# A change to a kernel

A Trainium2 kernel in raw Bass. Each change is traced through the code before it is run; then its result is given, and at the end why.

## The inputs

From the reference program:

~~~python
D_MODEL = 1024
BATCH = 1
SEQ = 512
DEPTH = 2
N_META = 16
POOL_WIDTH = D_MODEL // 2
POOL_WINDOWS = (2, 4, 8, 16)
POOL_GROUPS = len(POOL_WINDOWS)
POOL_GROUP_DIM = POOL_WIDTH // POOL_GROUPS
N_HEADS = 8
QK_NOPE_DIM = 64
QK_ROPE_DIM = 32
QK_HEAD_DIM = QK_NOPE_DIM + QK_ROPE_DIM
V_HEAD_DIM = 64
MLA_WIDTH = N_HEADS * V_HEAD_DIM
KV_LORA_RANK = 256
Q_LORA_RANK = 768
ROPE_THETA = 10000.0
NORM_EPS = 1e-6
Q_BLOCK = 128
MASK_VALUE = -1e30
IN_SPLITS = (POOL_WIDTH, POOL_WIDTH, Q_LORA_RANK, KV_LORA_RANK, QK_ROPE_DIM, MLA_WIDTH, D_MODEL, D_MODEL)
D_IN = sum(IN_SPLITS)
IN_SPLIT_POINTS = tuple(int(v) for v in np.cumsum(IN_SPLITS)[:-1])
DEPTH_2 = 1
N_ATTN_HEADS = 8
SUB_HEAD_DIM = 64
V_HEAD_DIM_2 = 2 * SUB_HEAD_DIM
ATTN_WIDTH = N_ATTN_HEADS * V_HEAD_DIM_2
LAMBDA_BASE = 0.8
LAMBDA_AMP = 0.6
LAMBDA_RATE = 0.3
LRU_WIDTH = 1024
LRU_BLOCKS = 8
LRU_BLOCK_DIM = LRU_WIDTH // LRU_BLOCKS
CONV_WIDTH = 4
CONV_PAD_LEFT = (CONV_WIDTH - 1) // 2
LRU_C = 8.0
def setup_inputs(seed=0):
    out = dict(first_inputs(seed))
    for name, value in second_inputs(seed + 1).items():
        if name != "x":
            out[name + "_2"] = value
    return out
def setup_inputs(seed=0):
    import zlib
    import numpy as np
    out = dict(_drawn_inputs(seed))
    spreads = {}
    factors = {'norm_gain': 3.384,
     'pool_scale': 7.432,
     'q_a_norm_gain': 8.0,
     'kv_a_norm_gain': 8.0,
     'q_norm_gain': 8.0,
     'k_norm_gain': 8.0,
     'b_gates_2': 47.126,
     'q_norm_gain_2': 24.272,
     'k_norm_gain_2': 12.934,
     'attn_subln_gain_2': 109.695,
     'lru_ba_2': 200.0,
     'lru_bi_2': 200.0,
     'norm2_gain_2': 9.779,
     'b_group_router_2': 34.634,
     'b_expert_router_2': 44.8,
     'norm1_gain_2': 3.254,
     'lambda_q1_2': 6.163,
     'lambda_k1_2': 5.797,
     'lambda_k2_2': 5.626,
     'conv_w_2': 27.728,
     'conv_b_2': 64.0,
     'lru_wa_2': 45.512,
     'lru_wi_2': 43.408,
     'lru_lambda_2': 41.824,
     'w_lru_o_2': 8.0}
    for name, (base, spread) in spreads.items():
        noise = np.random.default_rng([zlib.crc32(name.encode()), seed]).standard_normal(out[name].shape)
        drawn = base * np.exp(spread * noise) if base else spread * noise
        out[name] = __import__('jax').numpy.asarray(drawn.astype(out[name].dtype))
    for name, factor in factors.items():
        out[name] = (out[name] * factor).astype(out[name].dtype)
    return out
~~~

## The kernel

This version passes the check below. Parts that the changes do not touch are left out, as marked.

~~~python
import math
from contextlib import ExitStack
import numpy as np
import concourse.bass as bass
from concourse import mybir
from concourse.alu_op_type import AluOpType as ALU
F32 = mybir.dt.float32
I32 = mybir.dt.int32
F32R = mybir.dt.float32r
U32 = mybir.dt.uint32
ACT = mybir.ActivationFunctionType
AX = mybir.AxisListType
P = 128
D = 1024
DC = D // P
SEQ = 512
META = 16
T = META + SEQ
HALF = T // 2
LAYERS = 2
HEADS = 8
NOPE, ROPE, VD = 64, 32, 64
QK = NOPE + ROPE
QR, KVR = 768, 256
QC, KC = QR // P, KVR // P
POOLW = 512
PG = POOLW // P
# ... lines 28 to 33 left out
C_U, C_Z, C_Q, C_ROPE, C_ZM, C_GP, C_GM = 0, 512, 1024, 2048, 2080, 2592, 3616
R_L, R_A, R_B, R_R, R_S, R_X, R_M, R_W, R_P, R_Q, R_WT, R_END = (
# ... lines 36 to 41 left out
LOW = 2 * SLOT_F
ACCS = 4
# ... lines 44 to 56 left out
S = SEQ
QT = S // P
# ... lines 59 to 103 left out
class Counts:
# ... lines 105 to 107 left out
        self.slots = {}
        self.inside = None
        self.layer, self.before = None, {}
    def mark(self, sem, label=None, by=1):
        if self.layer == 0:
            self.before.setdefault(sem.name, self.value.get(sem.name, 0))
        self.value[sem.name] = self.value.get(sem.name, 0) + by
        if label is not None:
            assert (sem.name, label, self.layer) not in self.marks, label
# ... lines 117 to 136 left out
    def at(self, sem, label, back=0):
        if self.known is None:
            return 1
        marks = self.known.marks
        if self.layer is not None and back and self.layer == 0:
            return self.known.before[sem.name]
        if self.layer is not None and (sem.name, label, self.layer) in marks:
            return marks[sem.name, label, self.layer - back][1]
        key = (sem.name, label, None)
        loop, v = marks[key if key in marks else (sem.name, label, LAYERS - 1)]
        return self._value(sem.name, loop, v, back)
# ... lines 148 to 150 left out
        slots = self.known.slots
        return next(slots[label, x] for x in (self.layer, None, LAYERS - 1) if (label, x) in slots)
# ... lines 153 to 156 left out
def program(nc, a, out, known=None, debug=None):
    n = Counts(known)
    mark, at, now = n.mark, n.at, n.now
    with ExitStack() as ctx:
# ... lines 161 to 168 left out
        ring, ring_split = sb_split("ring", [P, LOW + DC * T])
# ... lines 170 to 176 left out
        qk, qk_split = sb_split("qk", [P, 2 * HEADS, T])
# ... lines 178 to 232 left out
        vflat = v_split[:, :, :].rearrange("p c t -> p (c t)")
        cn_up, cn_low = [work_split[:, c, :] for c in range(QC + KC)], [latent_split[:, c, :] for c in range(QC + KC)]
        flat_of = lambda x: x[:, :, :].rearrange("p c t -> p (c t)")
# ... lines 236 to 251 left out
        h2_low = [ring_split[:, LOW + c * T:LOW + c * T + S] for c in range(DC)]
        h2_up = [h_split[:, c, 0:S] for c in range(DC)]
# ... lines 254 to 258 left out
        q2, k2 = qk[:, 0:DC, 0:S], qk[:, DC:, 0:S]
        workf = work[:, :, :].rearrange("p c t -> p (c t)")
        v2 = workf[:, 0:QT * D].rearrange("p (j n) -> p j n", j=QT)
        merged = work[:, :, 0:S]
        lru_x = latent
        gelu = [zp[:, c, 0:S] if c < PG else o[:, c - PG, 0:S] for c in range(DC)]
        tmp = [v[:, i, :] for i in range(NT)]
        probs2 = [[gate[:, c, 0:S] for c in range(2)], [krope[:, c, 0:S] for c in range(2)],
                  [v[:, c, :] for c in range(2)]]
        padf = upad[:, :, :].rearrange("p c t -> p (c t)")
        probsT2 = [padf[:, i * S:(i + 1) * S].rearrange("p (j q) -> p j q", j=QT) for i in range(4)]
# ... lines 270 to 297 left out
        R = o[:, :, :].rearrange("p c t -> p (c t)")
        rot2 = const[:, K_ROT2:K_ROT2 + P]
        blocks = const[:, K_BD:K_BD + P]
        acc = ctx.enter_context(nc.psum_tensor("acc", [P, ACCS, 2, 512], F32))
        psum_filled = sem("psum_filled")
        act_evacuated = sem("act_evacuated")
        dve_evacuated = sem("dve_evacuated")
        act_made = sem("act_made")
        dve_made = sem("dve_made")
        pool_made = sem("pool_made")
# ... lines 308 to 341 left out
        def layer_granules(layer):
# ... lines 343 to 345 left out
            gp, gm = cut("gp", w, C_GP, 256, 4), cut("gm", w, C_GM, 256, 4)
# ... lines 347 to 392 left out
        for over in ("+",):
            shapes1["gate" + over], shapes1["up" + over] = (0, DC, HID), (1, DC, HID)
            shapes1["down" + over] = (2, HID // P, D)
        background = ([("z", i) for i in range(PG)] + [("pg", i) for i in range(PG)]
                      + [x for m in range(DC) for x in (("gp", m), ("yp", m))])
        items_of = [[(hd, i) for hd in range(HEADS) for i in tiles_of(l)] for l in range(LAYERS)]
        def background_at(step, steps):
            lo, hi = -(-step * len(background) // steps), -(-(step + 1) * len(background) // steps)
            return background[lo:hi]
        def gate_uses():
            order = []
            for x in background:
                if x[0] in ("z", "gp"):
                    order.append(x)
            order += [("zm", c) for c in range(PG)] + [("gm", m) for m in range(DC)]
            return {x: i for i, x in enumerate(order)}, order
        gate_no, gate_order = gate_uses()
        def gate_reader(x):
            return {"z": ("zs", x[1]), "gp": ("yp", x[1]), "zm": ("og", x[1]), "gm": ("mg", x[1])}[x[0]]
# ... lines 412 to 419 stand in the diff
            return tiles[3 * (u % 4):3 * (u % 4) + 3]
        JOBS_A = ([(("c", j), f"cq{j // 2}", j % 2) for j in range(QC + KC)]
                  + [(("u", j), f"u{j // 2}", j % 2) for j in range(PG)] + [(("rope", 0), "rope", 0)])
        JOBS_B = ([(("z", j), f"z{j // 2}", j % 2) for j in range(PG)]
                  + [x for m in range(DC) for x in ((("gp", m), f"gp{m // 2}", m % 2), (("yp", m), f"pup{m // 4}", m % 4))])
        JOBS_C = ([(("zm", j), f"zm{j // 2}", j % 2) for j in range(PG)]
                  + [x for m in range(DC) for x in ((("gm", m), f"gm{m // 2}", m % 2), (("ym", m), f"mup{m // 4}", m % 4))]
                  + [(("out", m), f"wo{m // 2}", m % 2) for m in range(DC)])
# ... lines 428 to 438 stand in the diff
                  + [(("v2w", g, j), f"v{g}", j) for g in range(4) for j in range(2)]
                  + [(("lx", c), f"lx{c // 2}", c % 2) for c in range(DC)]
                  + [(("lg", c), f"lg{c // 2}", c % 2) for c in range(DC)]
# ... lines 442 to 444 left out
        job_no2 = {x[0]: i for i, x in enumerate(JOBS_2)}
        EARLY2 = job_no2["lg", 0]
        up2 = [x[:, :, :].rearrange("p c t -> p (c t)")[:, i * D:(i + 1) * D].rearrange("p (k m) -> p k m", k=DC)
               for x in (o_split, zp_split) for i in range(2)]
        up2_late = [x[:, :, :].rearrange("p c t -> p (c t)")[:, 0:D].rearrange("p (k m) -> p k m", k=DC)
                    for x in (trig_split, krope_split)]
        def weight2_up(i):
            return up2[i % 4] if i < EARLY2 else up2_late[i % 2]
        def wide_up(i):
            x = (o_split, zp_split)[i // 2 % 2][:, :, :].rearrange("p c t -> p (c t)")[:, 0:2 * D]
            return x.rearrange("p (j k m) -> p j k m", j=2, k=DC)
        def columns2(name, j, of=ring):
            return weight2(name, of)[:, :, j * P:(j + 1) * P]
        LOW_BY_POOL = [job_no2["lx", c] for c in range(4, DC)]
# ... lines 459 to 480 left out
        def _(sp):
# ... lines 482 to 484 left out
            sp.wait_ge(pool_made, at(pool_made, "vrows"))
# ... lines 486 to 494 left out
            def load_granule(i, name, src):
                slot = PLACE1[i]
                before = [x for x, place in zip(LAST1[:i], PLACE1) if place == slot]
                if before or n.layer:
                    last = before[-1] if before else [x for x, place in zip(LAST1, PLACE1) if place == slot][-1]
                    sp.wait_ge(psum_filled, at(psum_filled, spent_in(last), back=not before))
# ... lines 501 to 557 left out
            for name in GRANULES2:
# ... lines 559 to 561 left out
                else:
                    last = [x for x, place in zip(LAST1, PLACE1) if place == slot][-1]
                    sp.wait_ge(psum_filled, at(psum_filled, spent_in(last)))
# ... lines 565 to 576 left out
                if name == "q0":
                    sp.wait_ge(dve_made, at(dve_made, ("tok", "kv", NT - 1)))
                    sp.dma_start(trig[:, :, 0:S], a["rotary"]).then_inc(const_loaded, 16)
# ... lines 580 to 618 left out
            if debug is not None:
# ... lines 620 to 623 left out
        def _(pe):
            jobs = []
            def released(before, by, layer):
                here, n.layer = n.layer, layer
                pe.wait_ge(by, at(by, before))
                n.layer = here
# ... lines 630 to 644 stand in the diff
            def loaded(name):
                slot = shapes1[name][0]
                pe.wait_ge(w1_loaded[slot], at(w1_loaded[slot], name))
            def product(label, reader, lhs, rhs, rows_=P, at_row=0, before=None):
                dst = accumulator(label, reader)
                for k, w in enumerate(lhs):
                    if before:
                        before(k)
                    for half in range(2):
                        ins = nc.tensor.matmul(dst[at_row:at_row + rows_, half, 0:HALF], w,
                                               rhs(k)[:, half * HALF:(half + 1) * HALF],
                                               start=(k == 0), stop=(k == len(lhs) - 1),
                                               skip_group_check=True)
                done(ins, label)
            def product_split(label, reader, up, low, before=None):
                jobs_, j = job_no[label]
                _, name, column = jobs_[j]
                dst = accumulator(label, reader)
                by = pool_made if jobs_ is JOBS_B else dve_made
                pe.wait_ge(by, at(by, ("wlow",) + label))
                w1, w0 = weight_up(jobs_, j), columns(name, column, ring_split)
                last, rows_ = w1.shape[1] - 1, w1.shape[2]
                for k in range(last + 1):
                    if before:
                        before(k)
                    for half in range(2):
                        c = slice(half * HALF, (half + 1) * HALF)
                        for i, (w, x) in enumerate(((w1, up[k]), (w1, low[k]), (w0, up[k]))):
                            ins = nc.tensor.matmul(dst[0:rows_, half, 0:HALF], w[:, k, :], x[:, c],
                                                   start=(k == 0 and i == 0), stop=(k == last and i == 2),
                                                   skip_group_check=True)
                done(ins, label)
            def first_products():
                dst = [accumulator(("c", c), act_evacuated) for c in range(2)]
                for k in range(DC):
                    pe.wait_ge(dve_made, at(dve_made, ("hlow", k)))
                    for c in range(2):
                        if k == 0:
                            pe.wait_ge(dve_made, at(dve_made, ("wlow", "c", c)))
                        w1, w0 = weight_up(JOBS_A, c), columns("cq0", c, ring_split)
                        for half in range(2):
                            t = slice(half * HALF, (half + 1) * HALF)
                            for i, (w, x) in enumerate(((w1, h_up[k]), (w1, h_low[k]), (w0, h_up[k]))):
                                ins = nc.tensor.matmul(dst[c][:, half, 0:HALF], w[:, k, :], x[:, t],
                                                       start=(k == 0 and i == 0), stop=(k == DC - 1 and i == 2),
                                                       skip_group_check=True)
# ... lines 691 to 697 left out
            pe.wait_ge(pool_made, at(pool_made, "vrows"))
# ... lines 699 to 719 left out
            pe.wait_ge(pool_made, at(pool_made, "ones"))
            for n.layer in range(LAYERS):
                items, units = items_of[n.layer], units_of[n.layer]
                STEPS, UNITS = len(items) + 3, len(units)
                chunk = lambda x: (lambda k: x[:, k, :])
                first_products()
                for c in range(2, QC + KC):
                    product_split(("c", c), act_evacuated, h_up, h_low)
                    if c == 2:
                        product("ss_h", act_evacuated, [ones[:, :]], lambda k: sum_sq,
                                before=lambda k: pe.wait_ge(square_sum, at(square_sum, "sum", back=1)))
                for j in range(PG):
                    product_split(("u", j), dve_evacuated, h_up, h_low)
                    if j == 0:
                        pe.wait_ge(pool_made, at(pool_made, "ckv_sum"))
# ... lines 735 to 737 left out
                def unit(j):
# ... lines 739 to 742 left out
                    if kind == "kv" and i == 0:
                        pe.wait_ge(dve_made, at(dve_made, ("wlow", "kvb")))
                    for k in range(count):
# ... lines 746 to 748 left out
                        if kind == "q":
                            if begins and k % 2 == 0:
                                pe.wait_ge(pool_made, at(pool_made, ("wlow", "qb", k // 2)))
                            w1 = q_up[k // 2][:, k % 2 * 2 * width:(k % 2 + 1) * 2 * width]
                            w0 = weight(f"qb{k // 2}", ring_split)[:, k % 2, :]
                        else:
                            w1, w0 = kv_up[:, k * D:(k + 1) * D], weight("kvb", ring_split)[:, k, :]
                        up, low = cn_up[first + k][:, t0:t0 + nt], cn_low[first + k][:, t0:t0 + nt]
                        for half in range(2):
                            c = slice(half * width, (half + 1) * width)
                            for part, (x, w) in enumerate(((up, w1), (low, w1), (up, w0))):
                                ins = nc.tensor.matmul(dst[0:nt, half, 0:width], x, w[:, c],
                                                       start=(k == 0 and part == 0), stop=(k == count - 1 and part == 2),
                                                       skip_group_check=True)
# ... lines 763 to 785 left out
                def scores(s):
                    hd, i = items[s]
# ... lines 788 to 796 left out
                def turn(s):
                    hd, i = items[s]
# ... lines 799 to 806 left out
                def values(s):
                    hd, i = items[s]
# ... lines 809 to 812 left out
                    for j in range(i + 1):
                        nk = TILES[j][1]
                        ins = nc.tensor.matmul(dst[r:r + VD, 0, 0:nt], v[0:nk, j, hd * VD:(hd + 1) * VD],
                                               probsT[s % 2][0:nk, j, 0:nt], start=(j == 0), stop=(j == i),
                                               skip_group_check=True)
                    done(ins, ("o", s))
                def back(x):
# ... lines 820 to 829 left out
                    else:
                        product_split(x, dve_evacuated, zp_up, zp_low,
                                      before=(lambda k: pe.wait_ge(pool_made, at(pool_made, ("zplow", k))))
# ... lines 833 to 863 left out
            def product3(label, reader, up, low, before=None):
                i = job_no2[label]
                _, name, j = JOBS_2[i]
                dst = accumulator(label, reader)
                by = pool_made if i in LOW_BY_POOL else dve_made
                pe.wait_ge(by, at(by, ("wlow",) + label))
                w1, w0 = weight2_up(i), columns2(name, j, ring_split)
                for k in range(DC):
                    if before:
                        before(k)
                    for i, (w, x) in enumerate(((w1, up[k]), (w1, low[k]), (w0, up[k]))):
                        ins = nc.tensor.matmul(dst[:, 0, :], w[:, k, :], x, start=(k == 0 and i == 0),
                                               stop=(k == DC - 1 and i == 2), skip_group_check=True)
                done(ins, label)
# ... lines 878 to 881 left out
            product2("ss_1", act_evacuated, [ones[:, :]], lambda k: sum_sq[:, META:T],
                     before=lambda k: pe.wait_ge(square_sum, at(square_sum, "sum")))
            def first_pair():
                dst = [accumulator(("qk", c), act_evacuated) for c in range(2)]
                for c in range(2):
                    pe.wait_ge(dve_made, at(dve_made, ("wlow", "qk", c)))
# ... lines 888 to 893 left out
                for c in range(2):
                    for k in range(DC):
                        if c == 0:
                            pe.wait_ge(pool_made, at(pool_made, ("h2low", k)))
# ... lines 898 to 916 left out
            for g in range(4):
                name = f"v{g}"
                for j in range(2):
                    pe.wait_ge(dve_made, at(dve_made, ("wlow", "v2w", g, j)))
                i = job_no2["v2w", g, 0]
                for pair in range(2):
                    dst = accumulator(("v2", g, pair), act_evacuated)
                    for side in range(2):
                        rows_ = slice((2 * pair + side) * P, (2 * pair + side + 1) * P)
                        w1, w0 = wide_up(i), weight2(name, ring_split)
                        for k in range(DC):
                            for part, (x, w) in enumerate(((h2_up, w1[:, :, k, :]), (h2_low, w1[:, :, k, :]),
                                                           (h2_up, w0[:, k, :]))):
                                ins = nc.tensor.matmul(dst[:, side, 0:WIDE], x[k][:, rows_], w,
# ... lines 931 to 941 stand in the diff
                                           start=True, stop=True)
# ... lines 943 to 970 stand in the diff
                if c >= LAG:
                    pe.wait_ge(act_made, at(act_made, ("sqo", c - LAG)))
                    product2(("oss", c - LAG), act_evacuated, [ones[:, :]], on(tmp[(c - LAG) % 2]))
            def lru(u):
# ... lines 975 to 978 left out
                if d == 0:
                    pe.wait_ge(pool_made, at(pool_made, ("conv", c)))
                dst = accumulator(("lru", u), act_evacuated)
                for kind in range(2):
                    ins = nc.tensor.matmul(dst[:, kind, :], weight2(name)[:, 8 * kind + 4 * d + c % 4, :],
                                           lru_x[:, c, 0:S], start=True, stop=True)
                done(ins, ("lru", u))
# ... lines 986 to 1058 left out
            def three(dst, up, low, w_up_, w_low_, start, stop):
                for i, (x, w) in enumerate(((up, w_up_), (low, w_up_), (up, w_low_))):
                    ins = nc.tensor.matmul(dst, x, w, start=start and i == 0, stop=stop and i == 2,
                                           skip_group_check=True)
# ... lines 1063 to 1174 left out
        def _(act):
# ... lines 1176 to 1194 left out
            def upper(dst, src, label):
                nc.scalar.activation(dst, src, ACT.Copy).then_inc(act_made, 1)
                mark(act_made, label)
            def weights_upper(jobs_, i):
                if i < len(jobs_):
                    label, name, j = jobs_[i]
                    if name == "rope":
                        act.wait_ge(rope_loaded, at(rope_loaded, name))
# ... lines 1203 to 1216 stand in the diff
                        act.wait_ge(psum_filled, at(psum_filled, ("kv", NT - 1)))
                    upper(weight_up(jobs_, i), columns(name, j), ("wup",) + label)
            def weights2_upper(i):
                if i < len(JOBS_2):
# ... lines 1221 to 1223 left out
                    if i < 4:
                        act.wait_ge(psum_filled, at(psum_filled, ("ym" if i < 2 else "out", DC - 1)))
                    elif i == EARLY2:
                        act.wait_ge(dve_made, at(dve_made, ("qkr", 2 * DC - 1)))
                    elif i == EARLY2 + 1:
                        act.wait_ge(psum_filled, at(psum_filled, ("t2", len(items2) - 1)))
                    else:
                        act.wait_ge(psum_filled, at(psum_filled, job_done(i - (4 if i < EARLY2 else 2))))
                    upper(weight2_up(i), columns2(name, j), ("wup",) + label)
            def h_upper(c, of):
                act.wait_ge(dve_evacuated, of)
                g = LV * n.layer + c
                nc.scalar.activation(h_up[c], hres[:, c, :], ACT.Copy, scale=vecs[:, g:g + 1]).then_inc(act_made, 1)
# ... lines 1237 to 1247 left out
            for n.layer in range(LAYERS):
                items, units = items_of[n.layer], units_of[n.layer]
                STEPS, UNITS = len(items) + 3, len(units)
# ... lines 1251 to 1257 left out
                for c in range(QC + KC):
                    src = result(("c", c))
                    if c == 0:
                        act.wait_ge(square_sum, at(square_sum, "sum", back=1))
                    nc.scalar.activation(flat2(work[:, c, :]), src, ACT.Square)
                    nc.scalar.activation(flat2(latent[:, c, :]), src, ACT.Copy).then_inc(act_evacuated, 1)
# ... lines 1264 to 1345 left out
                for s in range(STEPS):
                    if s < len(items):
                        hd, i = items[s]
# ... lines 1349 to 1364 left out
                    if 2 <= s < len(items) + 2:
                        hd, i = items[s - 2]
# ... lines 1367 to 1372 left out
                        ins = nc.scalar.activation(probsT[s % 2][0:META, 0, 0:nt], src[0:META, 0, 0:nt], ACT.Copy)
                        if i:
                            ins = nc.scalar.activation(probsT[s % 2][:, 1:i + 1, 0:nt], src[:, 1:i + 1, 0:nt], ACT.Copy)
                        ins.then_inc(act_evacuated, 1)
                        mark(act_evacuated, ("t", s - 2))
                    if s >= 3:
                        hd, i = items[s - 3]
# ... lines 1380 to 1382 left out
                        r = VD * (hd % 2)
                        nc.scalar.activation(o[r:r + VD, hd // 2, t0:t0 + nt], acc[r:r + VD, slot, 0, 0:nt],
                                             ACT.Copy).then_inc(act_evacuated, 1)
                        mark(act_evacuated, ("o", s - 3))
                    for x in background_at(s, STEPS):
                        if x[0] == "pg":
                            act.wait_ge(dve_evacuated, at(dve_evacuated, x))
# ... lines 1390 to 1402 stand in the diff
                def merged_upper(m):
                    act.wait_ge(dve_made, at(dve_made, ("mg", m)))
                    upper(m_up[m], work[:, m, :], ("mup", m))
                for m in range(DC):
                    act.wait_ge(dve_evacuated, at(dve_evacuated, ("gm", m)))
# ... lines 1408 to 1422 stand in the diff
                        h_upper(m, of)
                        n.layer = here
                    squares(m, ("out", m), ("sq", m))
                    if m in (4, 5) and here + 1 < LAYERS:
                        n.layer = here + 1
                        weights_upper(JOBS_A, m - 4)
# ... lines 1429 to 1434 left out
            def result2(label):
                act.wait_ge(psum_filled, at(psum_filled, label))
                return acc[:, n.slot((label)), 0, :]
            def evacuated(ins, label):
                ins.then_inc(act_evacuated, 1)
                mark(act_evacuated, label)
# ... lines 1441 to 1468 left out
            for g in range(4):
                for pair in range(2):
                    result2(("v2", g, pair))
                    slot = n.slot(("v2", g, pair))
                    evacuated(nc.scalar.activation(v2[:, 2 * pair:2 * pair + 2, g * WIDE:(g + 1) * WIDE],
                                                   acc[:, slot, :, 0:WIDE], ACT.Copy), ("v2", g, pair))
# ... lines 1475 to 1478 left out
            for s in range(STEPS2):
                if s < len(items2):
                    act.wait_ge(psum_filled, at(psum_filled, ("s2", s)))
                    act.wait_ge(dve_made, at(dve_made, ("max2", s)))
                    if s >= 3:
                        act.wait_ge(psum_filled, at(psum_filled, ("t2", s - 3)))
                    slot = n.slot(("s2", s))
                    for c in range(2):
                        b = 2 * (s % 2) + c
                        ins = nc.scalar.activation(probs2[s % 3][c], acc[:, slot, c, :], ACT.Exp, scale=SCALE2,
# ... lines 1489 to 1508 stand in the diff
            def output_squares(c):
                if c >= 2:
                    act.wait_ge(psum_filled, at(psum_filled, ("oss", c - 2)))
                act.wait_ge(act_evacuated, at(act_evacuated, ("o2", len(items2) - 1)))
                made(nc.scalar.activation(tmp[c % 2], q2[:, c, :], ACT.Square), ("sqo", c))
            for c in range(2):
                output_squares(c)
            for c in range(DC + LAG):
                if c < DC:
                    evacuated(nc.scalar.activation(gelu[c], result2(("lg", c)), ACT.Copy), ("lg", c))
                    weights2_upper(job_no2["lg", c] + 2)
                if c >= LAG:
# ... lines 1521 to 1523 left out
                    elif i == 0:
                        act.wait_ge(pool_made, at(pool_made, ("conv", DC - 1)))
# ... lines 1526 to 1550 left out
            def gate2(label, col, i):
# ... lines 1552 to 1554 left out
                if i == 1 or i == 0:
                    act.wait_ge(psum_filled, at(psum_filled, ("t2", len(items2) - 1)))
# ... lines 1557 to 1707 left out
        def _(dve):
# ... lines 1709 to 1721 left out
            def evacuated(ins, label):
                ins.then_inc(dve_evacuated, 1)
                mark(dve_evacuated, label)
# ... lines 1725 to 1755 left out
            def weights_lower(jobs_, i):
                if i < len(jobs_):
                    label, name, j = jobs_[i]
                    lower(columns(name, j, ring_split), columns(name, j), weight_up(jobs_, i),
                          ("wlow",) + label, ("wup",) + label)
# ... lines 1761 to 1801 left out
            for n.layer in range(LAYERS):
                items, units = items_of[n.layer], units_of[n.layer]
                STEPS, UNITS = len(items) + 3, len(units)
# ... lines 1805 to 1861 left out
                def mixed(g):
                    w = 2 ** (g + 1)
                    dve.wait_ge(pool_made, at(pool_made, ("window", g)))
# ... lines 1865 to 1883 left out
                def unit_normed(j):
# ... lines 1885 to 1891 left out
                    part = y[:, :, NOPE:]
# ... lines 1893 to 1951 left out
                def normalise(s):
                    hd, i = items[s]
# ... lines 1954 to 1959 left out
                for s in range(STEPS):
                    if s < len(items):
                        hd, i = items[s]
# ... lines 1963 to 1969 left out
                        chain(nc.vector.tensor_reduce(top, src[:, 0:t0 + nt], AX.X, ALU.max))
                        made(ts(top, top, -SCALE1, None, ALU.mult), ("max", s))
                    if 1 <= s <= len(items):
# ... lines 1973 to 1979 stand in the diff
                    g = gate[:, gate_no["zm", c] % 2, :]
                    chain(stt(out=g, in0=g, scalar=1.0, in1=krope[:, c % 2, :], op0=ALU.add, op1=ALU.mult))
                    if c == 0:
                        dve.wait_ge(act_evacuated, at(act_evacuated, ("o", len(items) - 1)))
                        if n.layer == LAYERS - 1:
                            dve.wait_ge(pool_made, at(pool_made, "no_meta"))
                    made(nc.vector.tensor_tensor(o[:, c, :], o[:, c, :], g, ALU.mult), ("og", c))
                for c in range(PG):
                    src = result(("zm", c))
                    if c >= 2:
                        dve.wait_ge(dve_made, at(dve_made, ("og", c - 2)))
                    evacuated(nc.vector.tensor_tensor(flat2(krope[:, c % 2, :]), src, flat2(inv[:, :]), ALU.mult),
# ... lines 1992 to 1998 stand in the diff
                def merged_lower(m):
                    lower(m_low[m], work[:, m, :], m_up[m], ("mlow", m), ("mup", m))
                for m in range(DC):
# ... lines 2002 to 2008 stand in the diff
                    dve.wait_ge(act_made, at(act_made, ("tanh", "gm", m)))
                    g = gate[:, gate_no["gm", m] % 2, :]
                    evacuated(stt(out=flat2(g), in0=flat2(g), scalar=1.0, in1=src, op0=ALU.add, op1=ALU.mult),
# ... lines 2012 to 2025 stand in the diff
                        n.layer = here + 1
                        if m:
                            h_lower(m - 1)
                        if m in (4, 5):
                            weights_lower(JOBS_A, m - 4)
# ... lines 2031 to 2041 left out
            def result2(label):
                dve.wait_ge(psum_filled, at(psum_filled, label))
                return acc[:, n.slot((label)), 0, :]
# ... lines 2045 to 2055 left out
            def qk_turned(c):
# ... lines 2057 to 2061 left out
                dve.wait_ge(pool_made, at(pool_made, ("cos", c)))
# ... lines 2063 to 2087 left out
            def weigh(s):
                dve.wait_ge(act_evacuated, at(act_evacuated, ("s2", s)))
# ... lines 2090 to 2095 left out
            for s in range(STEPS2):
                if s < len(items2):
                    dve.wait_ge(psum_filled, at(psum_filled, ("s2", s)))
# ... lines 2099 to 2163 left out
            for m in range(DC):
                if m == 0:
                    dve.wait_ge(act_evacuated, at(act_evacuated, ("o2", len(items2) - 1)))
# ... lines 2167 to 2243 left out
            evacuated(nc.vector.tensor_copy(R[:, R_P:R_P + 80], src[:, 0:80]), "places")
            dve.wait_ge(dve_evacuated, at(dve_evacuated, "places"))
# ... lines 2246 to 2375 left out
        def _(pool):
            nc.gpsimd.memset(vrows2, 0.0).then_inc(pool_step, 1)
            mark(pool_step)
            nc.gpsimd.memset(vrows, 0.0).then_inc(pool_made, 1)
            mark(pool_made, "vrows")
            nc.gpsimd.memset(ones[:, :], 1.0).then_inc(pool_made, 1)
# ... lines 2382 to 2402 left out
            def low_part(dst, src, up, of, label):
                pool.wait_ge(act_made, at(act_made, of))
                nc.gpsimd.tensor_tensor(dst, src, up.bitcast(F32), ALU.subtract).then_inc(pool_made, 1)
# ... lines 2406 to 2410 left out
            for n.layer in range(LAYERS):
                pool.wait_ge(square_sum, at(square_sum, "sum", back=1))
                for c in range(1, QC + KC):
# ... lines 2414 to 2425 left out
                    else:
                        ins.then_inc(pool_made, 1)
# ... lines 2428 to 2432 left out
                for g in range(PG):
# ... lines 2434 to 2452 left out
                    ins.then_inc(pool_made, 1)
# ... lines 2454 to 2554 left out
~~~

## The check

Each version is built for the chip and then run in the instruction-level simulator with its race detector on. The run must end, and the outputs must be finite and agree with the reference within bounds. A version can fail by a data race, a semaphore race, a deadlock, NaN or inf, wrong values, a read of memory that it has not written, or a refusal by the build. The simulator fills memory that was never written with NaN and refuses most reads of bytes that still belong to an earlier tile.

## Change 1, to the kernel above

~~~diff
--- before.py
+++ after.py
@@ -412,8 +412,12 @@
         LAG = 4
         items2 = [(hd, i) for hd in range(HEADS) for i in range(QT)]
         STEPS2 = len(items2) + 3
+        LX_PASSES = 3 * DC
+        passes_at = [0, LX_PASSES] + [5] * (len(items2) - 2) + [9, 9, 0]
+        passes_to = [sum(passes_at[:step]) for step in range(STEPS2 + 1)]
+        assert passes_to[-1] == DC * LX_PASSES
         def background2_at(step):
-            return range((step * DC) // STEPS2, ((step + 1) * DC) // STEPS2)
+            return range(passes_to[step] // LX_PASSES, passes_to[step + 1] // LX_PASSES)
         lru_units = [(d, c) for c0 in range(0, DC, 2) for d in range(DIRS) for c in (c0, c0 + 1)]
         def unit_tiles(u):
             tiles = [k2[:, i, :] for i in range(DC)] + [padf[:, i * S:(i + 1) * S] for i in range(4)]
@@ -428,11 +432,13 @@
         job_no = {x[0]: (jobs_, i) for jobs_ in (JOBS_A, JOBS_B, JOBS_C) for i, x in enumerate(jobs_)}
         up_early = [flat_of(o_split)[:, i * D:(i + 1) * D] for i in range(2)] \
             + [flat_of(zp_split)[:, 2 * (PAD + T):2 * (PAD + T) + D]]
-        up_last = [vflat[:, i * D:(i + 1) * D] for i in range(2)]
+        up_last = [flat_of(qk_split)[:, HEADS * T + i * D:HEADS * T + (i + 1) * D] for i in range(4)]
         up_middle = [kropef_split[:, 0:D], flat_split[:, 3 * T + 2 * NT * P:3 * T + 2 * NT * P + D]]
+        def places_up(jobs_):
+            return up_early if jobs_ is JOBS_A else up_middle if jobs_ is JOBS_B else up_last
         def weight_up(jobs_, i):
             _, name, _ = jobs_[i]
-            places = up_early if jobs_ is JOBS_A else up_middle if jobs_ is JOBS_B else up_last
+            places = places_up(jobs_)
             x = places[i % len(places)].rearrange("p (k m) -> p k m", m=P)
             return x[:, :, 0:QK] if name == "rope" else x[:, 0:shapes1[name][1], :]
         JOBS_2 = ([(("qk", c), f"{'qk'[c // DC]}{c % DC // 2}", c % 2) for c in range(2 * DC)]
@@ -630,15 +636,16 @@
             def accumulator(label, reader):
                 slot = len(jobs) % ACCS
                 if len(jobs) >= ACCS:
-                    released(*jobs[-ACCS])
-                jobs.append((label, reader, n.layer))
+                    for x in jobs[-ACCS]:
+                        released(*x)
+                jobs.append([(label, reader, n.layer)])
                 n.slots[label, n.layer] = slot
                 return acc[:, slot, :, :]
             def done(ins, label):
                 ins.then_inc(psum_filled, 1)
                 mark(psum_filled, label)
             def drained():
-                last = {x[1].name: x for x in jobs[-ACCS:]}
+                last = {x[1].name: x for users in jobs[-ACCS:] for x in users}
                 for x in last.values():
                     released(*x)
                 jobs.clear()
@@ -931,11 +938,36 @@
                                                        start=(k == 0 and part == 0),
                                                        stop=(k == DC - 1 and part == 2), skip_group_check=True)
                     done(ins, ("v2", g, pair))
+            before2 = jobs[-ACCS:]
+            before2 = {(len(jobs) - len(before2) + i) % ACCS: users for i, users in enumerate(before2)}
+            users2 = {}
+            def place2_of(label, reader, slot, part):
+                for x in [users2[slot, part]] if (slot, part) in users2 else before2.get(slot, []):
+                    released(*x)
+                users2[slot, part] = (label, reader, n.layer)
+                n.slots[label, n.layer] = slot
+                return acc[:, slot, :, :]
+            def lx_passes(step):
+                for x in range(passes_to[step], passes_to[step + 1]):
+                    c, x = divmod(x, LX_PASSES)
+                    k, part = divmod(x, 3)
+                    label, i = ("lx", c), job_no2["lx", c]
+                    if x == 0:
+                        by = pool_made if i in LOW_BY_POOL else dve_made
+                        pe.wait_ge(by, at(by, ("wlow",) + label))
+                        lx_at.append(place2_of(label, act_evacuated, 3, 1)[:, 1, :])
+                    w1, w0 = weight2_up(i), columns2(f"lx{c // 2}", c % 2, ring_split)
+                    w, moved = ((w1, h2_up), (w1, h2_low), (w0, h2_up))[part]
+                    ins = nc.tensor.matmul(lx_at[-1], w[:, k, :], moved[k], start=x == 0, stop=x == LX_PASSES - 1,
+                                           skip_group_check=True)
+                    if x == LX_PASSES - 1:
+                        done(ins, label)
+            lx_at = []
             def scores2(s):
                 hd, i = items2[s]
                 if s == 0:
                     pe.wait_ge(dve_made, at(dve_made, ("qkr", 2 * DC - 1)))
-                dst = accumulator(("s2", s), act_evacuated)
+                dst = place2_of(("s2", s), act_evacuated, s % 2, 0)
                 for c in range(2):
                     r = slice(SUB * c, SUB * c + SUB)
                     ins = nc.tensor.matmul(dst[:, c, :], q2[r, hd, i * P:(i + 1) * P], k2[r, hd, :],
@@ -943,28 +975,28 @@
                 done(ins, ("s2", s))
             def turn2(s):
                 pe.wait_ge(dve_made, at(dve_made, ("p2", s)))
-                dst = accumulator(("t2", s), act_evacuated)
+                dst = place2_of(("t2", s), act_evacuated, 2, s % 2)
                 for j in range(QT):
-                    ins = nc.tensor.transpose(dst[:, 0, j * P:(j + 1) * P], probs2[s % 3][0][:, j * P:(j + 1) * P],
+                    ins = nc.tensor.transpose(dst[:, s % 2, j * P:(j + 1) * P], probs2[s % 3][0][:, j * P:(j + 1) * P],
                                               ident)
                 done(ins, ("t2", s))
             def values2(s):
                 hd, i = items2[s]
                 pe.wait_ge(act_evacuated, at(act_evacuated, ("t2", s)))
-                dst = accumulator(("o2", s), act_evacuated)
+                dst = place2_of(("o2", s), act_evacuated, 3, s % 4 + 2)
                 for j in range(QT):
-                    ins = nc.tensor.matmul(dst[:, 0, 0:P], v2[:, j, hd * P:(hd + 1) * P], probsT2[s % 4][:, j, :],
+                    ins = nc.tensor.matmul(dst[:, 0, s % 4 * P:(s % 4 + 1) * P], v2[:, j, hd * P:(hd + 1) * P], probsT2[s % 4][:, j, :],
                                            start=(j == 0), stop=(j == QT - 1))
                 done(ins, ("o2", s))
             for s in range(STEPS2):
                 if s < len(items2):
                     scores2(s)
-                for c in background2_at(s):
-                    product3(("lx", c), act_evacuated, h2_up, h2_low)
+                lx_passes(s)
                 if 2 <= s < len(items2) + 2:
                     turn2(s - 2)
                 if s >= 3:
                     values2(s - 3)
+            jobs[:] = [[x for (slot, part), x in users2.items() if slot == i] for i in range(ACCS)]
             for c in range(DC + LAG):
                 if c < DC:
                     product3(("lg", c), act_evacuated, h2_up, h2_low)
@@ -1203,14 +1235,14 @@
                     else:
                         slot = shapes1[name][0]
                         act.wait_ge(w1_loaded[slot], at(w1_loaded[slot], name))
-                    depth = 3 if jobs_ is JOBS_A else 2
+                    depth = len(places_up(jobs_))
                     if i >= depth:
                         act.wait_ge(psum_filled, at(psum_filled, jobs_[i - depth][0]))
                     elif jobs_ is JOBS_A:
                         if n.layer:
                             act.wait_ge(psum_filled, at(psum_filled, ("ym" if i < 2 else "out", DC - 1), back=1))
                     elif jobs_ is JOBS_C:
-                        act.wait_ge(psum_filled, at(psum_filled, ("o", len(items_of[n.layer]) - 1)))
+                        act.wait_ge(psum_filled, at(psum_filled, ("s", len(items_of[n.layer]) - 1)))
                     elif i == 0:
                         act.wait_ge(psum_filled, at(psum_filled, "k_pe"))
                     else:
@@ -1390,13 +1422,14 @@
                             upper(zp_up[x[1]], zp[:, x[1], :], ("zpup", x[1]))
                         else:
                             weights_upper(JOBS_B, job_no[x][1] + 2)
-                for i in range(2):
-                    weights_upper(JOBS_C, i)
+                    if s in (STEPS - 3, STEPS - 2):
+                        weights_upper(JOBS_C, 2 * (s - STEPS + 3))
+                        weights_upper(JOBS_C, 2 * (s - STEPS + 3) + 1)
                 for c in range(PG):
                     act.wait_ge(dve_evacuated, at(dve_evacuated, ("zm", c)))
                     nc.scalar.activation(gate_free(("zm", c)), krope[:, c % 2, :], ACT.Tanh, scale=0.5).then_inc(act_made, 1)
                     mark(act_made, ("tanh", "zm", c))
-                    weights_upper(JOBS_C, c + 2)
+                    weights_upper(JOBS_C, c + 4)
                 for c in range(PG):
                     act.wait_ge(dve_made, at(dve_made, ("og", c)))
                     upper(o_up[c], o[:, c, :], ("oup", c))
@@ -1408,15 +1441,15 @@
                     g = gate[:, gate_no["gm", m] % 2, :]
                     nc.scalar.activation(g, g, ACT.Tanh, scale=0.5).then_inc(act_made, 1)
                     mark(act_made, ("tanh", "gm", m))
-                    weights_upper(JOBS_C, job_no["gm", m][1] + 2)
+                    weights_upper(JOBS_C, job_no["gm", m][1] + 4)
                     if m:
                         merged_upper(m - 1)
-                    weights_upper(JOBS_C, job_no["ym", m][1] + 2)
+                    weights_upper(JOBS_C, job_no["ym", m][1] + 4)
                 merged_upper(DC - 1)
                 nc.scalar.activation(small[:, 14:15], small[:, 1:2], ACT.Sqrt)
                 here = n.layer
                 for m in range(DC):
-                    weights_upper(JOBS_C, job_no["out", m][1] + 2)
+                    weights_upper(JOBS_C, job_no["out", m][1] + 4)
                     if here + 1 < LAYERS:
                         of = at(dve_evacuated, ("out", m))
                         n.layer = here + 1
@@ -1489,20 +1522,23 @@
                                                    bias=rt[:, 0, b:b + 1], accum_out=rt[:, 0, 4 + b:5 + b])
                     evacuated(ins, ("s2", s))
                 for c in background2_at(s):
-                    evacuated(nc.scalar.activation(lru_x[:, c, 1:1 + S], result2(("lx", c)), ACT.Copy), ("lx", c))
+                    result2(("lx", c))
+                    evacuated(nc.scalar.activation(lru_x[:, c, 1:1 + S], acc[:, 3, 1, :], ACT.Copy), ("lx", c))
                     if job_no2["lx", c] + 4 < EARLY2:
                         weights2_upper(job_no2["lx", c] + 4)
                 if s == STEPS2 - 4:
                     weights2_upper(EARLY2)
                 if 2 <= s < len(items2) + 2:
-                    src = result2(("t2", s - 2)).rearrange("p (j q) -> p j q", j=QT)
+                    result2(("t2", s - 2))
+                    src = acc[:, 2, s % 2, :].rearrange("p (j q) -> p j q", j=QT)
                     if s >= 6:
                         act.wait_ge(psum_filled, at(psum_filled, ("o2", s - 6)))
                     evacuated(nc.scalar.activation(probsT2[(s - 2) % 4], src, ACT.Copy), ("t2", s - 2))
                 if s >= 3:
                     hd, i = items2[s - 3]
-                    evacuated(nc.scalar.activation(q2[:, hd, i * P:(i + 1) * P], result2(("o2", s - 3))[:, 0:P],
-                                                   ACT.Copy), ("o2", s - 3))
+                    result2(("o2", s - 3))
+                    evacuated(nc.scalar.activation(q2[:, hd, i * P:(i + 1) * P],
+                                                   acc[:, 3, 0, (s - 3) % 4 * P:((s - 3) % 4 + 1) * P], ACT.Copy), ("o2", s - 3))
             weights2_upper(EARLY2 + 1)
             act.wait_ge(dve_made, at(dve_made, "neg_abs"))
             made(nc.scalar.activation(decay[:, 1, :], decay[:, 1, :], ACT.Exp), "lam_e")
@@ -1973,7 +2009,7 @@
                         normalise(s - 1)
                     for x in background_at(s, STEPS):
                         back(x)
-                for i in range(2):
+                for i in range(4):
                     weights_lower(JOBS_C, i)
                 def out_gated(c):
                     dve.wait_ge(act_made, at(act_made, ("tanh", "zm", c)))
@@ -1992,7 +2028,7 @@
                               ("zm", c))
                     if c:
                         out_gated(c - 1)
-                    weights_lower(JOBS_C, c + 2)
+                    weights_lower(JOBS_C, c + 4)
                 out_gated(PG - 1)
                 for c in range(PG):
                     lower(o_low[c], o[:, c, :], o_up[c], ("olow", c), ("oup", c))
@@ -2002,7 +2038,7 @@
                     src = result(("gm", m))
                     evacuated(nc.vector.tensor_tensor(flat2(gate_free(("gm", m))), src, flat2(inv[:, :]), ALU.mult),
                               ("gm", m))
-                    weights_lower(JOBS_C, job_no["gm", m][1] + 2)
+                    weights_lower(JOBS_C, job_no["gm", m][1] + 4)
                     if m:
                         merged_lower(m - 1)
                     src = result(("ym", m))
@@ -2012,14 +2048,14 @@
                               ("ym", m))
                     dve.wait_ge(dve_evacuated, at(dve_evacuated, ("ym", m)))
                     made(nc.vector.tensor_tensor(work[:, m, :], work[:, m, :], g, ALU.add), ("mg", m))
-                    weights_lower(JOBS_C, job_no["ym", m][1] + 2)
+                    weights_lower(JOBS_C, job_no["ym", m][1] + 4)
                 merged_lower(DC - 1)
                 here = n.layer
                 for m in range(DC):
                     src = result(("out", m))
                     evacuated(stt(out=flat2(hres[:, m, :]), in0=src, scalar=0.25, in1=flat2(hres[:, m, :]),
                                   op0=ALU.mult, op1=ALU.add), ("out", m))
-                    weights_lower(JOBS_C, job_no["out", m][1] + 2)
+                    weights_lower(JOBS_C, job_no["out", m][1] + 4)
                     if here + 1 < LAYERS:
                         if m:
                             dve.wait_ge(dve_evacuated, at(dve_evacuated, ("out", m - 1)))
~~~

### Trace

1. The hunks, in order.
- `passes_at`, `passes_to`, `background2_at`: the 24 matmuls of each `lx` job are spread over the steps.
- `up_last` becomes four places in `qk_split` from element `HEADS*T`; `places_up` is new.
- `accumulator` and `drained`: a `jobs` entry becomes a list of users.
- `place2_of`, `lx_passes`: fixed PSUM places; `lx` in `acc[:, 3, 1]`; `s2` in slot `s % 2`.
- `turn2` writes `acc[:, 2, s % 2]`; `values2` writes `acc[:, 3, 0]`, columns `s % 4 * P`, key `(3, s % 4 + 2)`; `jobs[:]` is rebuilt.
- ACT `weights_upper`: depth 4 for `JOBS_C`, first wait on `("s", last)`; the first four uppers move into the step loop; lookahead `+ 4`.
- ACT evacuations of `lx`, `t2`, `o2` follow the new places.
- DVE `weights_lower` lookahead `+ 4`.

2. Pass counts. `items2` has 8 × 4 = 32 entries, `STEPS2` = 35. `passes_at` has 2 + 30 + 3 = 35 entries, summing 0 + 24 + 150 + 18 = 192 = 8 × 24, so the assert holds. `passes_to[2]` = 24 and `passes_to[s]` = 24 + 5(s − 2) up to s = 32 (174), then 183, 192, 192. `lx 0` ends in step 1; `lx 1` starts in step 2 and ends in step 6 (`passes_to[7]` = 49); `lx 7` ends in step 33. ACT's `background2_at` uses the same table, so each evacuation sits in the step of the last matmul.

3. PSUM layout. `acc` is [P, 4, 2, 512] fp32; each `[slot, side]` is 512 fp32, one 2 KiB bank, number 2·slot + side. `s2`: banks 0–1 or 2–3. `t2`: bank 4 or 5. `o2`: bank 6 for every s. `lx`: bank 7. The `lx` group stays open across steps, but no other `start=True` matmul lands in bank 7, so its bits survive. In bank 6 each `o2` group of four matmuls is issued whole before the next; the next start clears bits and leaves data, so waiting columns stay readable.

4. Who orders bank 6? PE side: `place2_of(("o2", s), act_evacuated, 3, s % 4 + 2)` releases only `users2[3, s % 4 + 2]`, that is `("o2", s − 4)`. The other wait in `values2` is `act_evacuated` at `("t2", s)`. ACT order within step u: `s2 u`, any `lx`, `t2 (u − 2)`, `o2 (u − 3)`. So `t2 s` is marked in step s + 2, and the next evacuation is `o2 (s − 1)`, in the same step.

5. First trips. `values2(0)`, PE step 3: key (3, 2) is new, so it waits for `before2[3]` and `t2 0`, and writes columns 0:128. ACT step 3: `s2 3`, `t2 1`, then the copy of `acc[:, 3, 0, 0:128]`. PE step 4: `scores2(4)` waits `("s2", 2)` (ACT step 2); `lx_passes(4)` covers passes 34–38, none a start, no wait; `turn2(2)` waits `dve_made ("p2", 2)` and `("t2", 0)`; `values2(1)` waits `("t2", 1)` and `before2[3]`, and writes columns 128:256 on all 128 partitions. Does any of these waits follow ACT's copy `o2 0`? The `act_evacuated` values waited for are all marked before it. `p2 2` derives, through `weigh`, from `("s2", 2)`; `normalise`-side lines of the DVE loop (2090–2163) are left out, and the printed ones wait on `psum_filled ("s2", s)` only, with PE's `s2 4` issued before `values2(1)`. So the increment of `t2 1` frees PE's write into bank 6, and ACT's read of bank 6 simply follows `t2 1` in ACT's program order.

6. Middle and last trips. `values2(17)` in step 20 waits `t2 17` and `o2 13`, and writes columns 128:256 while ACT's next instruction reads 0:128 for `o2 16`. `values2(31)` in step 34 waits `t2 31`, `o2 27`, writes 384:512 beside the read of 256:384 for `o2 30`. The Trainium skill, page "PSUM — Partial Sum Buffer", states that a TensorE write and a ScalarE read on one bank and quadrant collide even at disjoint columns, with an error and wrong reads, and that guarding goes by bank. Before the change each `o2` job took a slot from `accumulator`, released as a whole. The pair is unordered by the printed waits at s = 1 and at most later s: a bank conflict.

7. Banks 4–5. `turn2(x)` writes side `x % 2` after `("t2", x − 2)`. ACT in step s reads `acc[:, 2, s % 2]` for `t2 (s − 2)`; the parity agrees. Alternate banks, each released by its last reader: closed. Banks 0–3: `scores2(s)` waits ACT's `("s2", s − 2)`, whose Exp came after `dve_made ("max2", s − 2)`, so DVE's read is covered too. Bank 7: a start waits `("lx", c − 1)` through key (3, 1). First users wait `before2[slot]`, mapped by job index modulo 4.

8. Deadlock around `lx`? `lx` jobs are indices 24–31, `EARLY2` = 32. In step 6 PE finishes `lx 1`, then starts `lx 2` (pass 48), waiting for ACT's evacuation of `lx 1` in ACT step 6. That needs `s2 6`, `max2 6`, `t2 3` and `lx 1` filled, all issued earlier on PE. Uppers for `lx 4`–`7` follow evacuations 0–3 and wait `job_done(i − 4)`, already met; their lows come from Pool (`LOW_BY_POOL`). Where DVE makes the lows of `lx 0`–`3`, now needed from step 1, is left out. `weights2_upper(EARLY2)` at step 31 waits `qkr`. No cycle shows.

9. `jobs[:]` holds four lists, so `accumulator` restarts at slot 4 % 4 = 0 and releases `jobs[-4]`, slot 0's users; slot 3 releases `lx 7` and `o2 28`–`31`. Mapping closed.

10. `up_last`. `qk` is 16 × 528 = 8448 elements; the places span 4224 to 4224 + 4096 = 8320, in bounds. ACT writes them after `psum_filled ("s", last)`, the last scores job. The body of `scores` is left out; whether anything later reads rows 8–15 is not printed. `s ∈ (STEPS − 3, STEPS − 2)`: the last scores has index `STEPS − 4`, issued on PE by then. ACT writes each place before `lower` (waiting `wup`) and PE (waiting `wlow`) read it. Reuse waits `jobs_[i − 4]`. The wider lookahead needs granules loaded four jobs ahead; `PLACE1` is left out. Phase two's `k2` writes follow all `out` jobs on PE. Nothing printed fails here; a fault in the unprinted lines would be met earlier, in phase one.

11. Weighing. The printed lines of phase one show no fault, with the ring placement and `scores` unseen. In phase two, PE's `values2(s)` write and ACT's `o2 (s − 1)` read share bank 6 with no semaphore between them, first at s = 1 and on most later steps. That lack of order holds on every schedule and ranks above the merely possible deadlock or race in omitted lines. The forecast is a PSUM bank conflict reported as a data race.

Verdict before the run: it fails with a data race (chance of passing: 24 in 100).

### Result

The version failed with a data race.

~~~text
PsumBankConflict: PSUM bank conflict (core 0): PE WRITE(acc) and the earlier Activation READ(acc) both use PSUM bank 6, partitions 0-31, and nothing orders them: the earlier instruction is Activation instruction #767 and engine PE is only synchronized with Activation instructions through #766.
Prior Instruction I-14148 : ACT Activation wait:S[psum_filled]>=468 out=[dt.float32@qk_set:[[8448, 128], [1, 128]]] in=[dt.float32@acc_set+3072:[[4096, 128], [1, 128]], 0, 1, 0] func=ActivationFunctionType.Copy  update:S[act_evacuated]++1
Current Instruction I-8604 :  PE Matmult wait:S[act_evacuated]>=297 out=[dt.float32@acc_set+3200:[[4096, 128], [1, 128]]] in=[dt.float32@upad_set+512:[[2176, 128], [1, 128]], dt.float32@work_set:[[4224, 128], [1, 128]]] start_tensor_calc=True stop_tensor_calc=False tile_size=(128, 128) tile_position=(0, 0) 
~~~

## Trying a fix

Steps 4 to 6 of the trace found this: the message's PE write at acc_set+3200 is `values2(1)` in bank 6, freed by `t2 1`, Activation #766. The Activation read at acc_set+3072, #767, is the copy of `o2 0`. Each `o2` must wait for the previous copy, so all need one key.

~~~diff
--- before.py
+++ after.py
@@ -984,5 +984,5 @@
                 hd, i = items2[s]
                 pe.wait_ge(act_evacuated, at(act_evacuated, ("t2", s)))
-                dst = place2_of(("o2", s), act_evacuated, 3, s % 4 + 2)
+                dst = place2_of(("o2", s), act_evacuated, 3, 0)
                 for j in range(QT):
                     ins = nc.tensor.matmul(dst[:, 0, s % 4 * P:(s % 4 + 1) * P], v2[:, j, hd * P:(hd + 1) * P], probsT2[s % 4][:, j, :],
~~~

Key (3, 0) makes every `values2(s)` wait for the copy of `o2 (s - 1)`, the ACT instruction directly after `t2 s`; its PE input was issued one step earlier, so no cycle arises. `lx` keeps key (3, 1) and bank 7, and the rebuilt `jobs` still holds `o2 31`, the last reader of bank 6. The remaining risk is a fault that the first one hid, in the left-out lowers or granule loads of `lx` and `lg`. Chance of passing: 82 in 100.

The patched version passed the check.

The pass confirms the order over bank 6. The patch cures the fault; it was not run on a chip. It gives up only the overlap of a `values2(s)` write with the copy before it, which one bank forbids. "so all need one key" is false: an explicit wait on the copy of `o2 (s - 1)` would also do. Alternating banks for `o2` would first need a spare bank, since this layout uses all eight. "every `values2(s)`" fails at s = 0, which waits for `before2[3]`. The `s % 4` columns now buy nothing.

## Why change 1 failed

The rule is in the Trainium skill, page "PSUM — Partial Sum Buffer": two engines on one bank and quadrant collide even at disjoint columns. Before the change, `accumulator` gave each `o2` job a whole slot and released it whole, so its columns never mattered. By that page a chip would raise `PSUM_COLLISION` and likely read wrong data when the two overlap (not run).

The trace in hindsight. Steps 4 to 6 decided it. Two steps are loose in their reasons: step 5 says that the printed DVE lines wait on `psum_filled` only, though `weigh` has a printed wait on `act_evacuated` at `("s2", s)`, and step 8 counts `max2 6`, which DVE makes, among the work issued on PE. Step 5 leaned on DVE lines left out; the message settles that nothing there orders the pair. Steps 8 and 10 rested on unprinted lines (the lows of `lx 0`–`3`, `scores`, `PLACE1`); the patched version leaves the phase-one changes and the pass schedule untouched, so those doubts close for the simulator. The trace named no second fault, and the run of the patched version showed none.

To carry over. When a change packs successive matmul results into column ranges of one PSUM bank, compute each job's bank and quadrants, and check that the PE write is ordered after the latest earlier ScalarE or VectorE access to that bank in a shared quadrant, not just after the last reader of the same columns.
